# A change to a kernel

A Trainium2 kernel in raw Bass for eight cores. Each change is traced through the code before it is run; then its result is given, and at the end why.

## The inputs

From the reference program:

~~~python
D_MODEL = 1024
BATCH = 1
SEQ = 512
DEPTH = 1
MEM_LEN = 256
N_BRANCH = 3
CONV_WIDTH = D_MODEL // 2
CONV_TAPS = 3
SSM_WIDTH = D_MODEL // 2
SSM_GROUP = 16
SSM_GROUPS = SSM_WIDTH // SSM_GROUP
SSM_STATE = 64
XATTN_HEADS = 4
XATTN_HEAD_DIM = 128
XATTN_WIDTH = XATTN_HEADS * XATTN_HEAD_DIM
D_FF = 4 * D_MODEL
GATE_COLS = N_BRANCH * D_MODEL
IN_COLS = GATE_COLS + 3 * CONV_WIDTH + SSM_WIDTH + XATTN_WIDTH
ALPHA = (2.0 * DEPTH) ** 0.25
BETA = (8.0 * DEPTH) ** -0.25
LN_EPS = 1e-5
DT_MIN = 1e-3
DT_MAX = 1e-1
kernel_name = "hybrid_gated_conv_s5_xattn_deepnorm"
~~~

The reference program's inputs, by name, type and shape, before any split over the cores:

~~~text
x: float32 [1, 512, 1024]
mem: float32 [1, 256, 1024]
w_in: float32 [1, 1024, 5632]
b_gate: float32 [1, 3072]
conv_w: float32 [1, 3, 512]
w_conv_out: float32 [1, 512, 1024]
ssm_lam_re: float32 [1, 32, 64]
ssm_lam_im: float32 [1, 32, 64]
ssm_log_dt: float32 [1, 32]
ssm_b_re: float32 [1, 32, 64, 16]
ssm_b_im: float32 [1, 32, 64, 16]
ssm_c_re: float32 [1, 32, 16, 64]
ssm_c_im: float32 [1, 32, 16, 64]
ssm_d: float32 [1, 512]
w_glu: float32 [1, 512, 2048]
w_kv: float32 [1, 1024, 1024]
w_xattn_out: float32 [1, 512, 1024]
w_out: float32 [1, 1024, 1024]
ln1_g: float32 [1, 1024]
ln1_b: float32 [1, 1024]
w_up: float32 [1, 1024, 4096]
b_up: float32 [1, 4096]
w_down: float32 [1, 4096, 1024]
b_down: float32 [1, 1024]
ln2_g: float32 [1, 1024]
ln2_b: float32 [1, 1024]
~~~

## The kernel

This version passes the check below. Parts that the changes do not touch are left out, as marked.

~~~python
import math
from collections import namedtuple
from contextlib import ExitStack
import numpy as np
import concourse.bass as bass
from concourse import mybir
F32 = mybir.dt.float32
F32R = mybir.dt.float32r
I32 = mybir.dt.int32
ALU = mybir.AluOpType
ACT = mybir.ActivationFunctionType
AX = mybir.AxisListType
CORES = 8
P = 128
S, D, M = 512, 1024, 256
OWN = S // CORES
PREFIX = S - OWN
HALF = D // 2
KD = D // P
CW = D // 2
CB = CW // P
HEADS = CB
MT = M // P
GCH, NST = 16, 64
PAIRS = CW // GCH // 2
BP = PAIRS // CB
CHUNK = P
CHUNKS = S // CHUNK
LAST0 = 3 * CHUNK
OWN0 = PREFIX
D_FF = 4 * D
FP = D_FF // D
ALPHA = 2.0 ** 0.25
EPS = 1e-5
SCALE = float(P) ** -0.5
GATE_COLS = 3 * D
CONV_COL, U_COL, Q_COL = GATE_COLS, GATE_COLS + 3 * CW, GATE_COLS + 4 * CW
UNIT = 2048
SLOTS = 10
PARTS = [("x0", 1), ("u0", 1), ("x1", 1), ("u1", 1), ("ch", 4), ("g0", 4), ("g1", 4), ("bq", 4), ("mem", 1), ("kv", 4),
         ("g2", 4), ("conv", 2), ("xo", 2), ("glub", 2), ("glua", 2), ("out", 4), ("up", 4 * FP), ("down", 4 * FP)]
FIRST = {}
N_UNITS = 0
# ... lines 44 to 46 left out
U_ROOM, MEM_ROOM, KV_ROOM = SLOTS, SLOTS + 1, SLOTS + 3
ROOMS = {FIRST["glub"]: U_ROOM, FIRST["glua"]: MEM_ROOM, FIRST["glua"] + 1: MEM_ROOM + 1, FIRST["up"] + 4: KV_ROOM}
N_PLACES = SLOTS + len(ROOMS)
PLACE = []
# ... lines 51 to 54 left out
HALF_UNIT = UNIT // 2
SPLIT_BUFS = 3
SPLIT_UNITS = [FIRST["u1"]] + [FIRST["ch"] + i for i in range(4)] + [FIRST["kv"] + i for i in range(4)]
N_DVE_HALVES = 2 * 5
BU_AT = 4
DIRECT = [n for n in range(N_UNITS) if n not in SPLIT_UNITS + [FIRST["x0"], FIRST["x1"], FIRST["mem"]]]
def used(n):
    return DIRECT.index(n) + 1
def half_of(name, kt):
    if name == "u1":
        return kt // 2
    return 2 * SPLIT_UNITS.index(FIRST[name]) + kt
LAM_RE, LAM_IM, LOG_DT = 0, PAIRS, 2 * PAIRS
B_RE = 3 * PAIRS
B_IM = B_RE + PAIRS * GCH
D_SKIP = B_IM + PAIRS * GCH
TAPS = D_SKIP + CB
B_UP = TAPS + 3 * CB
IDENT = B_UP + D_FF // P
STEPS = IDENT + P
N_PARAMS = STEPS + CHUNK
B_DOWN, LN_ROWS = 6, 8
BIAS_ROWS = 16
UNREAD = {ACT.Exp: 41, ACT.Gelu_apprx_tanh: 42, ACT.Sigmoid: 43, ACT.Sqrt: 44}
MAGIC = 1.5 * 2.0 ** 23
LOG2E = 1.0 / math.log(2.0)
LN2_HI, LN2_LO = 0.693359375, math.log(2.0) - 0.693359375
TWO_PI_1 = 6.28125
TWO_PI_2 = round((2 * math.pi - TWO_PI_1) * 2 ** 19) / 2.0 ** 19
TWO_PI_3 = 2 * math.pi - TWO_PI_1 - TWO_PI_2
ANGLE_MAX = 1.0e5
TURN = 2 * 3.1415925
DT, MAG, ANG, TURNS, T1, T2, T3, T4, KR, KI, RDEN, A128R, A128I, A64R, A64I = range(15)
SIN, COS = range(2)
SEMAPHORES = """
    rates_in params_in c_in bias_in
    unit_used half_used hi_ready lo_ready kv_lo u0_hi u0_lo x_hi x_lo xo_ready mem_hi mem_lo
    u_out k_out k_T kT_out v_out bt_done bt_out uo_T uo_out e_done e_out m_done m_read acc_used
    c_out cz_ready cz_T conv_read z_ready bq_out bq_T bqT_out bu_done bu_read
    gates_out scores_done neg_max exps_done probs_ready probs_T pT_out o_done o_out
    states_ready y_done y_ready ys_ready gb_out merged m_T mT_out
    gain_done gain_out ln_stats ln_mixed var_ready sd_ready x1_ready x1_T x1T_out
    hpre_ready h_T relu_act h_ready result_ready
    angles sines bd_ready powers_ready mag_ready zeros_ready quarter_ready alpha_ready mixers_ready c_ready
    dve_chain pool_chain
""".split()
def build(nc, xu_in, xT_in, mem_in, units_in, params_in, c_in, bias_in, out):
    with ExitStack() as stack:
        def sbuf(name, *dims, dt=F32):
            return stack.enter_context(nc.sbuf_tensor(name, [P, *dims], dt))
        def two_turns(first, then, n):
            with nc.sbuf_tensor(first, [P, n], F32R) as parts:
                pass
            return parts, sbuf(then, n)
        def part(region, at, *dims):
            n = int(np.prod(dims))
            flat = region[:, at:at + n]
            if len(dims) == 1:
                return flat
            names = "abcd"[:len(dims)]
            return flat.rearrange(f"p ({' '.join(names)}) -> p {' '.join(names)}", **dict(zip(names[1:], dims[1:])))
        KS = KD // 2
        W1 = PAIRS * (OWN + 1)
        N_DECAYS = 4 * W1
# ... lines 119 to 126 left out
        params = sbuf("params", N_PARAMS)
        biases = sbuf("biases", HALF)
        xo = sbuf("xo", KD, OWN)
        bd_room = sbuf("bd_room", 2 * PAIRS * 2 * GCH)
# ... lines 131 to 138 left out
        small = sbuf("small", 64)
        alpha_I = sbuf("alpha_I", P)
        ps = stack.enter_context(nc.psum_tensor("ps", [P, 8, 512], F32))
        xh, xl = (part(x_parts, i * KS * S, KS, S) for i in range(2))
        x3h, x3l = (part(x_parts, 2 * KS * S + i * KS * P, KS, P) for i in range(2))
        E = [part(x_room, c * PAIRS * CHUNK, PAIRS, CHUNK) for c in range(2)]
# ... lines 145 to 152 left out
        u0_parts = w_hi[SPLIT_BUFS - 1], w_lo[SPLIT_BUFS - 1]
        late = iter(np.cumsum([0, 4 * HALF, 2 * M, 2 * MT * P, HEADS * OWN, CB * OWN, 2 * CW // 2, 2 * CW, 2 * HALF]))
        gains = part(split_room, next(late), 4, HALF)
        probs = part(split_room, next(late), 2, M)
        pT = part(split_room, next(late), 2 * MT, P)
# ... lines 158 to 160 left out
        C = part(split_room, next(late), 2, PAIRS, 2 * GCH)
        sg23 = part(split_room, next(late), 2, HALF)
        sg = [sg01[:, 0, :], sg01[:, 1, :], sg23[:, 0, :], sg23[:, 1, :]]
        u = part(u_room, 0, CHUNKS, CW)
# ... lines 165 to 169 left out
        turn_r, turn_i, run_r = (part(powers, i * W1, PAIRS, OWN + 1) for i in range(3))
        mm = part(powers, 0, 3, HALF)
        mT, x1, res = (part(powers, (3 + i) * HALF, HALF) for i in range(3))
        tmp64, kT = part(bu_room, 0, PAIRS, OWN), part(bu_room, PAIRS * OWN, HEADS, M)
        angle = [part(x_room, 2 * KS * (S + P), PAIRS, CHUNK), pw[1]]
        late_phases = [part(kv_room, c * PAIRS * (CHUNK - OWN - 1), PAIRS, CHUNK - OWN - 1) for c in range(2)]
        phase_r, phase_i = (phases[:, c, :, 1:] for c in (COS, SIN))
        Bd = part(bd_room, 0, 2, PAIRS, 2 * GCH).rearrange("p c q (g e) -> p c q g e", g=2)
        bq_rows, bqT = (part(bd_room, i * CW, CW) for i in range(2))
        BT = part(bu_room, 0, 2, CB, P)
        b_tmp = part(bu_room, 0, 4, PAIRS, GCH)
        uOwn = part(uo_room, 0, CW)
        cy = part(uo_room, 0, 2, CB, OWN)
        c_rows, cz_rows = (part(bu_room, 2 * CB * P + i * CW, CW) for i in range(2))
        ident, steps = (params[:, c:c + P] for c in (IDENT, STEPS))
        avg, diff = mixers[:, 0, :], mixers[:, 1, :]
        nmax, rmax, rsum, rinv = (small[:, 2 * i:2 * i + 2] for i in range(4))
        bn6, mv, mix = small[:, 8:14], small[:, 14:16], small[:, 16:19]
        ve, sd, ry, rt = (small[:, 20 + i:21 + i] for i in range(4))
        eps = small[:, 24:26]
        quarter = small[:, 26:28]
        s = namedtuple("Semaphores", SEMAPHORES)(*[stack.enter_context(nc.semaphore(n)) for n in SEMAPHORES])
        def several(name, n):
            return [stack.enter_context(nc.semaphore(f"{name}{i}")) for i in range(n)]
        unit_in, first_in = several("unit_in", N_PLACES), several("first_in", 2)
        last_in, out_in = several("last_in", 5), several("out_in", 2)
        U_BANK, C_BANK, H_BANK, CZ_BANK, UO_BANK, BT_BANK = 0, 4, 5, 4, 0, (0, 1)
        E_BANK, M_BANK, BU_BANK, B_BANK, Q_BANK, BQT_BANK = (0, 1), (2, 4), 2, 6, 7, 0
        K_BANK, V_BANK, KT_BANK, S_BANK, PT_BANK, O_BANK = (1, 6), (7, 0), (1, 7), 0, 7, 0
        GATE_BANK, YA_BANK, Y_BANK, YC_BANK, GA_BANK, GB_BANK = (6, 5, 5), 2, 3, 4, 5, 1
        MT_BANK, OUT_BANK, GAIN_BANK, LN_BANK, X1T_BANK = 7, 6, (0, 3, 4, 0), (7, 1), 5
        UP_BANK, HT_BANK, DOWN_BANK = (0, 1, 3, 6), ((7, 5), (4, 0)), 2
        def bank(i):
            return ps[:, i, :]
        def states_of(first, n):
            return ps[:, first:first + 2, :].rearrange("p a n -> p (a n)").rearrange("p (q n) -> p q n", n=n)[:, 0:PAIRS, :]
        def bu_of(c):
            return ps[:, BU_BANK:BU_BANK + BP, c * CB * OWN:(c + 1) * CB * OWN].rearrange("p a (b t) -> p b a t", t=OWN)
        def by_pair(a):
            return a.rearrange("p (b a) t -> p b a t", a=BP)
        def raw_half(n, i):
            return places[PLACE[n]][:, i * HALF_UNIT:(i + 1) * HALF_UNIT]
        def first_x(i):
            return places[i][:, 0:HALF_UNIT].rearrange("p (t n) -> p t n", n=S)
        def first_w(i):
            return places[i][:, HALF_UNIT:UNIT]
        def first_x_cols(cols):
            return ring[:, 0:2, 0:HALF_UNIT].rearrange("p a (t n) -> p a t n", n=S)[:, :, :, cols]
        def by_load(a):
            return a.rearrange("p (a t) n -> p a t n", a=2)
        def raw_kts(n, cols):
            return places[PLACE[n]].rearrange("p (t n) -> p t n", n=cols)
        def landed(engine, n):
            if n in (FIRST["x0"], FIRST["u0"]):
                engine.wait_ge(first_in[0], 16)
                engine.wait_ge(first_in[1], 16)
            else:
                engine.wait_ge(unit_in[PLACE[n]], 16 * PLACE[2:n + 1].count(PLACE[n]))
        block = stack.enter_context(nc.Block())
        @block.tensor
        def _(pe):
            def unit(n):
                landed(pe, n)
                return places[PLACE[n]]
            def transpose(dst, src):
                return pe.transpose(dst, src, ident)
            def own_x(kt):
                return xo[:, kt, :]
            def mm3(dst, lhs, rhs, start, stop):
                pe.matmul(dst, lhs[0], rhs[0], start=start, stop=False)
                pe.matmul(dst, lhs[0], rhs[1], start=False, stop=False)
                return pe.matmul(dst, lhs[1], rhs[0], start=False, stop=stop)
            def split_half(i):
                if i < N_DVE_HALVES:
                    pe.wait_ge(s.lo_ready, i + 1)
                else:
                    pe.wait_ge(s.kv_lo, i - N_DVE_HALVES + 1)
                return w_hi[i % SPLIT_BUFS], w_lo[i % SPLIT_BUFS]
            def cut(parts, at):
                return [a[:, at] for a in parts]
            def halves(b, rows, w, start, stop):
                for h in range(2):
                    last = pe.matmul(ps[h * OWN:(h + 1) * OWN, b, :], rows, w[:, h * HALF:(h + 1) * HALF], start=start, stop=stop)
                return last
            def add_rows(b, row, start, stop):
                for h in range(2):
                    last = pe.matmul(ps[h * OWN:(h + 1) * OWN, b, :], ident[:, row + h:row + h + 1].broadcast_to([P, OWN]), biases[:],
                                     start=start, stop=stop)
                return last
            def stream(name, b, rows, kts, first=0, bias=None, start=True, end=True):
                if bias is not None:
                    add_rows(b, bias, True, False)
                for kt in range(kts):
                    n = FIRST[name] + first + kt // 2
                    if n == N_UNITS - 1 and kt % 2:
                        for i in range(2):
                            pe.wait_ge(last_in[3 + i], 16)
                            cols = slice(i * HALF // 2, (i + 1) * HALF // 2)
                            w = raw_half(n, 1)[:, i * HALF:(i + 1) * HALF]
                            for h in range(2):
                                last = pe.matmul(ps[h * OWN:(h + 1) * OWN, b, cols], rows(kt), w[:, h * HALF // 2:(h + 1) * HALF // 2],
                                                 start=False, stop=i == 1)
                        last.then_inc(s.unit_used, 1)
                        return last
                    if n >= N_UNITS - 2:
                        pe.wait_ge(last_in[kt - kts + 4], 16)
                        w = raw_half(n, kt % 2)
                    else:
                        w = unit(n)[:, (kt % 2) * D:(kt % 2 + 1) * D]
                    last = halves(b, rows(kt), w, kt == 0 and start and bias is None, kt == kts - 1 and end)
                    if kt % 2:
                        last.then_inc(s.unit_used, 1)
                return last
            pe.wait_ge(first_in[0], 16)
            for kt in range(KS // 2):
                x_rows = first_x(0)[:, kt, :]
                w = first_w(0)[:, kt * CW:(kt + 1) * CW]
                for a in range(CHUNKS):
                    pe.matmul(bank(U_BANK + a), x_rows[:, a * P:(a + 1) * P], w, start=kt == 0, stop=False)
            pe.wait_ge(s.x_lo, 1)
            pe.wait_ge(s.u0_lo, 1)
            for kt in range(KS // 2):
                for a in range(CHUNKS):
                    last = mm3(bank(U_BANK + a), (x0h[:, kt, a * P:(a + 1) * P], x0l[:, kt, a * P:(a + 1) * P]),
                               cut(u0_parts, slice(kt * CW, (kt + 1) * CW)), False, False)
            last.then_inc(s.unit_used, 1)
            for kt in range(KS):
                if kt % 2 == 0:
                    pe.wait_ge(s.x_lo, kt // 2 + 2)
                    w = split_half(half_of("u1", kt))
                for a in range(CHUNKS):
                    last = mm3(bank(U_BANK + a), (xh[:, kt, a * P:(a + 1) * P], xl[:, kt, a * P:(a + 1) * P]),
                               cut(w, slice(kt % 2 * CW, (kt % 2 + 1) * CW)), False, kt == KS - 1)
                if kt % 2:
                    last.then_inc(s.half_used, 1)
# ... lines 305 to 348 left out
            for kt in range(KD):
# ... lines 350 to 355 left out
                if kt % 2:
                    last.then_inc(s.unit_used, 1)
            pe.wait_ge(s.bq_out, 2)
            pe.wait_ge(s.bt_out, 2)
# ... lines 360 to 407 left out
            def read_out(first, end):
                for q in range(first, end):
                    b, at = divmod(q, BP)
                    dst = ps[at * 2 * GCH:(at + 1) * 2 * GCH, Y_BANK, b * OWN:(b + 1) * OWN]
                    pe.matmul(dst, C[:, 0, q, :], state_r[:, q, :], start=True, stop=False)
                    last = pe.matmul(dst, C[:, 1, q, :], state_i[:, q, :], start=False, stop=True)
                return last
# ... lines 415 to 429 left out
            def gain_rows(i):
                add_rows(GAIN_BANK[i], LN_ROWS + 2 * i, True, True).then_inc(s.gain_done, 1)
            for i in range(2):
                gain_rows(i)
            pe.wait_ge(s.merged, 1)
            for i in range(4):
                last = transpose(ps[:, MT_BANK, i * P:(i + 1) * P], mm[:, 0, i * P:(i + 1) * P])
            last.then_inc(s.m_T, 1)
            gain_rows(2)
            pe.wait_ge(s.mT_out, 1)
            pe.wait_ge(s.alpha_ready, 1)
            def tile_of(rows, kt):
                h, nb = divmod(kt, 4)
                return rows[:, nb * P + h * OWN:nb * P + (h + 1) * OWN]
            stream("out", OUT_BANK, lambda kt: tile_of(mT, kt), 2, end=False)
            for kt in range(KD):
                h, j = divmod(kt, KD // 2)
                pe.matmul(ps[h * OWN:(h + 1) * OWN, OUT_BANK, j * P:(j + 1) * P], own_x(kt), alpha_I[:], start=False, stop=False)
            stream("out", OUT_BANK, lambda kt: tile_of(mT, kt + 2), KD - 2, first=1, start=False)
            add_rows(DOWN_BANK, B_DOWN, True, False)
            def mix_stats(n):
                pe.wait_ge(s.mixers_ready, 3)
                pe.matmul(ps[:, LN_BANK[n], 0:2], avg, eps, start=True, stop=False)
                pe.wait_ge(s.ln_stats, n + 1)
                pe.matmul(ps[:, LN_BANK[n], 0:2], avg, mv, start=False, stop=True)
                pe.matmul(ps[:, LN_BANK[n], 2:3], diff, mv[:, 0:1], start=True, stop=True).then_inc(s.ln_mixed, 1)
            mix_stats(0)
            pe.wait_ge(s.gain_out, 1)
            gain_rows(3)
            for i in range(4):
                pe.wait_ge(s.x1_ready, i // 2 + 1)
                last = transpose(ps[:, X1T_BANK, i * P:(i + 1) * P], x1[:, i * P:(i + 1) * P])
            last.then_inc(s.x1_T, 1)
            pe.matmul(bank(DOWN_BANK), alpha_I[:], x1, start=False, stop=False)
            pe.wait_ge(s.x1T_out, 1)
            pe.wait_ge(s.gain_out, 4)
            def turn_up(p):
                pe.wait_ge(s.hpre_ready, p + 1)
                if p >= 2:
                    pe.wait_ge(s.h_ready, p - 1)
                for i in range(4):
                    last = transpose(ps[:, HT_BANK[p % 2][i // 2], (i % 2) * P:(i % 2 + 1) * P], hpre[:, p % 2, i * P:(i + 1) * P])
                last.then_inc(s.h_T, 1)
            def up(p):
                stream("up", UP_BANK[p], lambda kt: tile_of(x1T, kt), KD, first=4 * p)
            def down(p):
                pe.wait_ge(s.h_ready, p + 1)
                return stream("down", DOWN_BANK, lambda kt: tile_of(hT[:, p], kt), KD, first=4 * p, start=False, end=p == FP - 1)
            up(0)
            for p in range(1, FP):
# ... lines 480 to 487 left out
        def _(sp):
            def freed(n):
                if n in DIRECT:
                    sp.wait_ge(s.unit_used, used(n))
                if n in SPLIT_UNITS:
                    i = 2 * (SPLIT_UNITS.index(n) + 1)
                    sp.wait_ge(s.lo_ready if i <= N_DVE_HALVES else s.kv_lo, i if i <= N_DVE_HALVES else i - N_DVE_HALVES)
                if n in (FIRST["x0"], FIRST["u0"]):
                    sp.wait_ge(s.unit_used, used(FIRST["u0"]))
                if n in (FIRST["x0"], FIRST["u0"], FIRST["x1"]):
                    sp.wait_ge(s.xo_ready, 2)
                    sp.wait_ge(s.x_lo, 4)
# ... lines 500 to 505 left out
            for n in range(2, N_UNITS):
# ... lines 507 to 522 left out
                if n >= N_UNITS - 2:
                    cuts = (0, D, 2 * D) if n == N_UNITS - 2 else (0, D, D + HALF, 2 * D)
                    for i in range(len(cuts) - 1):
                        at = slice(cuts[i], cuts[i + 1])
                        sp.dma_start(places[PLACE[n]][:, at], src[:, at]).then_inc(last_in[i + 2 * (n - N_UNITS + 2)], 16)
                else:
                    sp.dma_start(places[PLACE[n]], src).then_inc(unit_in[PLACE[n]], 16)
                if n == FIRST["u1"]:
                    sp.dma_start(params[:, B_RE:], params_in[:, B_RE:]).then_inc(s.params_in, 16)
            for i in range(2):
                sp.wait_ge(s.result_ready, i + 1)
                half = slice(i * HALF // 2, (i + 1) * HALF // 2)
                sp.dma_start(out[:, half], res[:, half]).then_inc(out_in[i], 16)
            for i in range(2):
                sp.wait_ge(out_in[i], 16)
        @block.gpsimd
        def _(pool):
            links = [0]
            def link(ins):
                ins.then_inc(s.pool_chain, 1)
                links[0] += 1
                pool.wait_ge(s.pool_chain, links[0])
            pool.memset(quarter[:, SIN:SIN + 1], 0.0).then_inc(s.quarter_ready, 1)
            pool.memset(quarter[:, COS:COS + 1], TURN / 4).then_inc(s.quarter_ready, 1)
            pool.memset(biases[:], 0.0).then_inc(s.zeros_ready, 1)
            pool.memset(bd_room[:], 0.0).then_inc(s.bd_ready, 1)
            pool.wait_ge(s.bd_ready, 1)
            pool.memset(u[OWN:P, CHUNKS - 1, :], 0.0).then_inc(s.bd_ready, 1)
            pool.wait_ge(s.bd_ready, 2)
            pool.wait_ge(s.u0_hi, 1)
            pool.tensor_tensor(u0_parts[1], first_w(1), u0_parts[0].bitcast(F32), ALU.subtract).then_inc(s.u0_lo, 1)
            landed(pool, FIRST["x0"])
            pool.tensor_copy(by_load(xo[:, 0:KS, :]), first_x_cols(slice(OWN0, S))).then_inc(s.xo_ready, 1)
            landed(pool, FIRST["x1"])
            pool.tensor_copy(xo[:, KS:KD, :], raw_kts(FIRST["x1"], S)[:, :, OWN0:]).then_inc(s.xo_ready, 1)
            pool.wait_ge(s.params_in, 16)
            pool.tensor_scalar(alpha_I[:], ident, ALPHA, None, ALU.mult).then_inc(s.alpha_ready, 1)
            pool.wait_ge(s.m_done, 1)
            link(pool.tensor_copy(mags, sm[:, MAG, :].unsqueeze(2).broadcast_to([P, PAIRS, OWN + 1])))
# ... lines 562 to 572 left out
            link(pool.tensor_scalar(avg, avg, 0.5, None, ALU.mult))
            pool.tensor_tensor(diff, ident, avg, ALU.subtract).then_inc(s.mixers_ready, 1)
            pool.memset(eps[:, 0:1], 0.0).then_inc(s.mixers_ready, 1)
            pool.memset(eps[:, 1:2], EPS).then_inc(s.mixers_ready, 1)
        @block.scalar
        def _(act):
            act.wait_ge(s.zeros_ready, 1)
            act.dma_start(biases[0:BIAS_ROWS], bias_in).then_inc(s.bias_in, 16)
            def copy(dst, src, done):
                act.activation(dst, src, ACT.Copy).then_inc(done, 1)
            def load_table(func):
                unread = UNREAD[func]
                act.activation(small[:, unread:unread + 1], ident[:, 0:1], func)
            def split_hi(first, end):
                for i in range(first, end):
                    n = SPLIT_UNITS[i // 2]
                    if i % 2 == 0:
                        landed(act, n)
                    if i >= SPLIT_BUFS:
                        act.wait_ge(s.half_used, i - SPLIT_BUFS + 1)
                    copy(w_hi[i % SPLIT_BUFS], raw_half(n, i % 2), s.hi_ready)
# ... lines 594 to 602 left out
            copy(by_load(x3h), first_x_cols(slice(LAST0, S)), s.x_hi)
            act.wait_ge(s.unit_used, used(FIRST["u0"]))
            split_hi(2, N_DVE_HALVES)
            act.wait_ge(s.half_used, half_of("u1", KS - 1) + 1)
# ... lines 607 to 614 left out
            for i, (c, turns) in enumerate(((SIN, TURN), (COS, -TURN))):
                act.wait_ge(s.angles, i + 1)
                act.activation(phases[:, c], angle[c][:, :, 0:OWN + 1], ACT.Sin, bias=quarter[:, c:c + 1], scale=turns).then_inc(s.sines, 1)
                act.activation(late_phases[c], angle[c][:, :, OWN + 1:], ACT.Sin, bias=quarter[:, c:c + 1], scale=turns).then_inc(s.sines, 1)
            def gate(g):
                act.wait_ge(s.unit_used, used(FIRST[f"g{g}"] + 3))
                act.activation(sg[g], bank(GATE_BANK[g]), ACT.Sigmoid).then_inc(s.gates_out, 1)
            gate(0)
            gate(1)
# ... lines 624 to 627 left out
            for c in range(2):
                act.wait_ge(s.bt_done, c + 1)
                copy(BT[:, c].rearrange("p b n -> p (b n)"), bank(BT_BANK[c]), s.bt_out)
            act.wait_ge(s.unit_used, used(FIRST["bq"] + 3))
            copy(bq_rows[:, 0:CW // 2], ps[:, B_BANK, 0:CW // 2], s.bq_out)
            copy(bq_rows[:, CW // 2:CW], ps[:, Q_BANK, 0:CW // 2], s.bq_out)
            split_hi(N_DVE_HALVES, N_DVE_HALVES + 1)
            act.wait_ge(s.bq_T, 1)
            copy(bqT, bank(BQT_BANK), s.bqT_out)
            split_hi(N_DVE_HALVES + 1, N_DVE_HALVES + SPLIT_BUFS)
            split_hi(N_DVE_HALVES + SPLIT_BUFS, 2 * len(SPLIT_UNITS))
            act.wait_ge(s.half_used, 2 * len(SPLIT_UNITS))
            act.dma_start(c_in_rows, c_in).then_inc(s.c_in, 16)
            for mt in range(MT):
                copy(k_rows[:, mt, :], bank(K_BANK[mt]), s.k_out)
            for mt in range(MT):
                copy(v[:, mt, :], bank(V_BANK[mt]), s.v_out)
            act.wait_ge(s.k_T, 1)
            for i in range(2):
                copy(kT[:, 2 * i:2 * i + 2, :].rearrange("p h m -> p (h m)"), bank(KT_BANK[i]), s.kT_out)
            act.wait_ge(s.params_in, 16)
            load_table(ACT.Exp)
            act.wait_ge(s.neg_max, 1)
            for nb in range(2):
                act.activation(probs[:, nb, :], ps[:, S_BANK, nb * M:(nb + 1) * M], ACT.Exp, bias=nmax[:, nb:nb + 1], scale=SCALE,
                               accum_out=rsum[:, nb:nb + 1]).then_inc(s.exps_done, 1)
            gate(2)
            act.wait_ge(s.probs_T, 1)
            copy(pT.rearrange("p a n -> p (a n)"), bank(PT_BANK), s.pT_out)
            act.wait_ge(s.o_done, 1)
            copy(oT.rearrange("p h t -> p (h t)"), ps[:, O_BANK, 0:HEADS * OWN], s.o_out)
            load_table(ACT.Gelu_apprx_tanh)
            act.wait_ge(s.y_ready, CB)
            act.activation(ysT, cy[:, 0], ACT.Gelu_apprx_tanh).then_inc(s.ys_ready, 1)
            load_table(ACT.Sigmoid)
            act.wait_ge(s.unit_used, used(FIRST["glub"] + 1))
            act.activation(sg[3], bank(GB_BANK), ACT.Sigmoid).then_inc(s.gb_out, 1)
            def gain_copy(i):
                act.wait_ge(s.gain_done, i + 1)
                copy(gains[:, i, :], bank(GAIN_BANK[i]), s.gain_out)
            gain_copy(0)
            gain_copy(1)
            act.wait_ge(s.m_T, 1)
            copy(mT, bank(MT_BANK), s.mT_out)
            load_table(ACT.Sqrt)
            gain_copy(2)
            def sqrt_var(n):
                act.wait_ge(s.var_ready, n + 1)
                act.activation(sd, ve, ACT.Sqrt).then_inc(s.sd_ready, 1)
            sqrt_var(0)
            gain_copy(3)
            act.wait_ge(s.x1_T, 1)
            copy(x1T, bank(X1T_BANK), s.x1T_out)
            def copy_up(p):
                act.wait_ge(s.unit_used, used(FIRST["up"] + 4 * p + 3))
                if p >= 2:
                    act.wait_ge(s.h_T, p - 1)
                copy(hpre[:, p % 2, :], bank(UP_BANK[p]), s.hpre_ready)
            def relu_up(p):
                act.wait_ge(s.h_T, p + 1)
                if p:
                    act.wait_ge(s.h_ready, p)
                for nb in range(2):
                    for h in range(2):
                        at = nb * P + h * OWN
                        c = B_UP + p * KD + 4 * h + nb
                        act.activation(relu[:, at:at + OWN], ps[:, HT_BANK[p % 2][0], at:at + OWN], ACT.Relu,
                                       bias=params[:, c:c + 1]).then_inc(s.relu_act, 1)
            copy_up(0)
# ... lines 697 to 702 left out
        def _(dve):
            links = [0]
            def link(ins):
                ins.then_inc(s.dve_chain, 1)
                links[0] += 1
                dve.wait_ge(s.dve_chain, links[0])
            def tt(dst, a, b, op):
                link(dve.tensor_tensor(dst, a, b, op))
            def sv(i):
                return sm[:, i, :]
            def vexp(dst, src):
                c, n, r, bits = sv(T1), sv(T2), sv(T3), smi[:]
                link(dve.tensor_scalar(c, src, -104.0, 89.0, ALU.max, ALU.min))
# ... lines 716 to 727 left out
            dve.wait_ge(s.x_hi, 1)
            dve.tensor_tensor(x0l, first_x(1), x0h.bitcast(F32), ALU.subtract).then_inc(s.x_lo, 1)
            dve.wait_ge(s.rates_in, 16)
            vexp(sv(DT), ld)
# ... lines 732 to 737 left out
            link(dve.tensor_scalar(sv(TURNS), sv(ANG), 1.0 / (2 * math.pi), None, ALU.mult))
            def split_lo(first, end, done=s.lo_ready):
                for i in range(first, end):
                    dve.wait_ge(s.hi_ready, i + 1)
                    dve.tensor_tensor(w_lo[i % SPLIT_BUFS], raw_half(SPLIT_UNITS[i // 2], i % 2), w_hi[i % SPLIT_BUFS].bitcast(F32),
                                      ALU.subtract).then_inc(done, 1)
            def split_kv(first, end):
                split_lo(N_DVE_HALVES + first, N_DVE_HALVES + end, s.kv_lo)
            for i in range(2):
                dve.wait_ge(s.x_hi, i + 2)
                dve.tensor_tensor(xl[:, 2 * i:2 * i + 2, :], raw_kts(FIRST["x1"], S)[:, 2 * i:2 * i + 2, :],
                                  xh[:, 2 * i:2 * i + 2, :].bitcast(F32), ALU.subtract).then_inc(s.x_lo, 1)
                split_lo(i, i + 1)
            dve.wait_ge(s.x_hi, 4)
            dve.tensor_tensor(by_load(x3l), first_x_cols(slice(LAST0, S)), by_load(x3h.bitcast(F32)), ALU.subtract).then_inc(s.x_lo, 1)
            dve.wait_ge(s.params_in, 16)
            table = [P, PAIRS, CHUNK]
# ... lines 755 to 757 left out
            split_lo(2, 3)
            dve.tensor_tensor(angle[SIN], angle[SIN], angle[COS], ALU.subtract).then_inc(s.angles, 1)
            dve.wait_ge(s.angles, 1)
            dve.scalar_tensor_tensor(angle[COS], angle[SIN], -1.0, angle[SIN], ALU.mult, ALU.max).then_inc(s.angles, 1)
            split_lo(3, N_DVE_HALVES)
            dve.wait_ge(s.c_out, 1)
            dve.tensor_tensor(cz_rows, c_rows, bank(H_BANK), ALU.mult).then_inc(s.cz_ready, 1)
            tt(sv(T4), lr, sv(DT), ALU.mult)
            vexp(sv(MAG), sv(T4))
# ... lines 767 to 774 left out
            for c, out_c in ((SIN, 1), (COS, 0)):
                link(dve.tensor_tensor(pw[out_c][:, :, 0:OWN + 1], pw[0][:, :, 0:OWN + 1], phases[:, c], ALU.mult))
                link(dve.tensor_tensor(pw[out_c][:, :, OWN + 1:], pw[0][:, :, OWN + 1:], late_phases[c], ALU.mult))
            dve.memset(small[:, 40:41], 0.0).then_inc(s.powers_ready, 1)
            dve.wait_ge(s.cz_T, 1)
            czT = bank(CZ_BANK).rearrange("p (b t) -> p b t", t=P)
# ... lines 781 to 827 left out
            def split_mem():
                landed(dve, FIRST["mem"])
                dve.wait_ge(s.half_used, half_of("ch", KD - 1) + 1)
                for i in range(2):
                    at = slice(i * KS, (i + 1) * KS)
                    dve.tensor_copy(mem_h[:, at, :], raw_kts(FIRST["mem"], M)[:, at, :]).then_inc(s.mem_hi, 1)
                for i in range(2):
                    dve.wait_ge(s.mem_hi, i + 1)
                    at = slice(i * KS, (i + 1) * KS)
                    dve.tensor_tensor(mem_l[:, at, :], raw_kts(FIRST["mem"], M)[:, at, :], mem_h[:, at, :].bitcast(F32),
                                      ALU.subtract).then_inc(s.mem_lo, 1)
            dve.wait_ge(s.m_done, 1)
            mr, mi = (states_of(M_BANK[c], CHUNKS * GCH).rearrange("p q (a c) -> p q a c", c=GCH) for c in range(2))
# ... lines 841 to 882 left out
            def flat(a):
                return a.rearrange("p q t -> p (q t)")
# ... lines 885 to 891 left out
            tt(tr, ri, phase_r, ALU.mult)
            dve.tensor_tensor(state_r, state_r, tmp64, ALU.subtract)
            dve.scalar_tensor_tensor(state_i, ti, -1.0, tr, ALU.mult, ALU.subtract).then_inc(s.states_ready, 1)
            dve.wait_ge(s.scores_done, 1)
            link(dve.tensor_reduce(rmax, bank(S_BANK).rearrange("p (a m) -> p a m", m=M), axis=AX.X, op=ALU.max))
            dve.tensor_scalar(nmax, rmax, -SCALE, None, ALU.mult).then_inc(s.neg_max, 1)
            dve.wait_ge(s.exps_done, 2)
# ... lines 899 to 903 left out
                dve.scalar_tensor_tensor(cy[:, 0, b, :], uT[:, b, :], params[:, D_SKIP + b:D_SKIP + b + 1],
                                         ps[:, Y_BANK, b * OWN:(b + 1) * OWN], ALU.mult, ALU.add).then_inc(s.y_ready, 1)
            m0, m1, m2 = (mm[:, i, :] for i in range(3))
            dve.wait_ge(s.unit_used, used(FIRST["conv"] + 1))
            dve.wait_ge(s.gates_out, 3)
            dve.wait_ge(s.y_done, 1)
            tt(m0, bank(YA_BANK), sg[0], ALU.mult)
            dve.wait_ge(s.unit_used, used(FIRST["xo"] + 1))
            tt(m1, bank(YC_BANK), sg[2], ALU.mult)
            tt(m0, m0, m1, ALU.add)
            dve.wait_ge(s.gb_out, 1)
            tt(m1, sg[1], sg[3], ALU.mult)
            dve.wait_ge(s.unit_used, used(FIRST["glua"] + 1))
            tt(m2, bank(GA_BANK), m1, ALU.mult)
            dve.tensor_tensor(m0, m0, m2, ALU.add).then_inc(s.merged, 1)
            def norm(n, row, gain, dst, done, pieces):
                link(dve.bn_stats(bn6, row))
                dve.bn_aggr(mv, bn6).then_inc(s.ln_stats, 1)
                dve.wait_ge(s.ln_mixed, n + 1)
                link(dve.tensor_copy(mix, ps[:, LN_BANK[n], 0:3]))
                dve.scalar_tensor_tensor(ve, mix[:, 2:3], mix[:, 2:3], mix[:, 1:2], ALU.mult, ALU.add).then_inc(s.var_ready, 1)
                link(dve.scalar_tensor_tensor(dst, row, mix[:, 0:1], gains[:, gain, :], ALU.subtract, ALU.mult))
                dve.wait_ge(s.var_ready, n + 1)
                dve.wait_ge(s.sd_ready, n + 1)
                link(dve.reciprocal(ry, sd))
                link(dve.scalar_tensor_tensor(rt, ry, ry, ve, ALU.mult, ALU.mult))
                link(dve.tensor_scalar(rt, rt, -0.5, 1.5, ALU.mult, ALU.add))
                tt(ry, ry, rt, ALU.mult)
                for i in range(pieces):
                    at = slice(i * HALF // pieces, (i + 1) * HALF // pieces)
                    dve.scalar_tensor_tensor(dst[:, at], dst[:, at], ry, gains[:, gain + 1, at], ALU.mult, ALU.add).then_inc(done, 1)
            dve.wait_ge(s.unit_used, used(FIRST["out"] + 3))
            dve.wait_ge(s.gain_out, 2)
            norm(0, bank(OUT_BANK), 0, x1, s.x1_ready, 2)
            for p in range(FP):
                dve.wait_ge(s.h_T, p + 1)
                if p:
                    dve.wait_ge(s.h_ready, p)
                for nb in range(2):
                    for h in range(2):
                        at = nb * P + h * OWN
                        c = B_UP + p * KD + 4 * h + 2 + nb
                        link(dve.tensor_scalar(relu[:, 2 * P + at:2 * P + at + OWN], ps[:, HT_BANK[p % 2][1], at:at + OWN],
                                               params[:, c:c + 1], 0.0, ALU.add, ALU.max))
                dve.wait_ge(s.relu_act, 4 * (p + 1))
                dve.tensor_tensor(hT[:, p, :], relu, relu, ALU.mult).then_inc(s.h_ready, 1)
            dve.wait_ge(s.unit_used, used(N_UNITS - 1))
            norm(1, bank(DOWN_BANK), 2, res, s.result_ready, 2)
def layout(x, mem, w_in, b_gate, conv_w, w_conv_out, ssm_lam_re, ssm_lam_im, ssm_log_dt, ssm_b_re, ssm_b_im, ssm_c_re,
           ssm_c_im, ssm_d, w_glu, w_kv, w_xattn_out, w_out, ln1_g, ln1_b, w_up, b_up, w_down, b_down, ln2_g, ln2_b):
    def k_units(w, per, cols):
        return w.reshape(-1, per, P, cols).transpose(0, 2, 1, 3).reshape(-1, P, UNIT)
    win = w_in[0]
    ch = win[:, CONV_COL + CW:CONV_COL + 3 * CW]
    bq = np.concatenate([win[:, CONV_COL:CONV_COL + CW], win[:, Q_COL:Q_COL + CW]], axis=1)
    gates = [win[:, g * D:(g + 1) * D] for g in range(3)]
    wide = [ch, gates[0], gates[1], bq, w_kv[0], gates[2], w_conv_out[0], w_xattn_out[0], w_glu[0][:, D:2 * D], w_glu[0][:, 0:D],
            w_out[0]] + [w_up[0][:, p * D:(p + 1) * D] for p in range(FP)] + [w_down[0]]
    units = np.concatenate([k_units(win[:, U_COL:U_COL + CW], UNIT // CW, CW)] + [k_units(w, UNIT // D, D) for w in wide])
    last = units[-1, :, D:].reshape(P, 2, 2, HALF // 2).transpose(0, 2, 1, 3).reshape(P, D)
    units = np.concatenate([units[:-1], np.concatenate([units[-1:, :, :D], last[None]], axis=2)])
    def states(a):
        return a.reshape(PAIRS, 2, NST, -1).transpose(1, 2, 0, 3).reshape(P, -1)
    log_dt = np.broadcast_to(ssm_log_dt[0].reshape(2 * PAIRS, 1), (2 * PAIRS, NST))
    ssm = np.concatenate([states(a) for a in (ssm_lam_re[0], ssm_lam_im[0], log_dt, ssm_b_re[0], ssm_b_im[0])], axis=1)
    c_rows = np.stack([w[0].reshape(PAIRS, 2, GCH, NST).transpose(1, 3, 0, 2) for w in (ssm_c_re, ssm_c_im)], axis=2)
    vec = np.concatenate([ssm_d[0].reshape(CB, P).T, conv_w[0].reshape(3 * CB, P).T, b_up[0].reshape(D_FF // P, P).T], axis=1)
    params = np.concatenate([ssm, vec, np.eye(P), np.tile(np.arange(CHUNK), (P, 1))], axis=1).astype(np.float32)
    bias = np.concatenate([a[0].reshape(-1, HALF) for a in (b_gate, b_down, ln1_g, ln1_b, ln2_g, ln2_b)])
    shared = dict(mem=mem[0].T.reshape(KD, P, M).transpose(1, 0, 2).reshape(P, UNIT), units=units[1:], params=params,
                  c=c_rows.reshape(P, 2, PAIRS, GCH), bias=bias)
    shared = {k: np.ascontiguousarray(a) for k, a in shared.items()}
    first = units[0]
    padded = np.concatenate([np.zeros((PREFIX, D), np.float32), x[0]])
    own = []
    for core in range(CORES):
        window = padded[core * OWN:core * OWN + S]
        window = np.concatenate([window[i:min(i + CHUNK, PREFIX)][::-1] for i in range(0, PREFIX, CHUNK)] + [window[PREFIX:S]])
        xT = window.T.reshape(2, KD // 2, P, S).transpose(0, 2, 1, 3).reshape(2, P, 2, HALF_UNIT)
        xu = np.concatenate([xT[0].transpose(1, 0, 2), first.reshape(P, 2, HALF_UNIT).transpose(1, 0, 2)], axis=2)
        own.append(dict(xu=np.ascontiguousarray(xu), xT=np.ascontiguousarray(xT[1].reshape(P, UNIT))))
    return shared, own
def program(nc, shapes):
    aps = {f"{name}_in": nc.dram_tensor(f"in_{name}", list(shape), F32, kind="ExternalInput").ap() for name, shape in shapes.items()}
    out = nc.dram_tensor("out", [P, HALF], F32, kind="ExternalOutput").ap()
    build(nc, **aps, out=out)
# ... lines 990 to 1001 left out
    rows = [result.results[core]["out"].reshape(2, OWN, HALF).transpose(1, 0, 2).reshape(OWN, D) for core in range(CORES)]
    return np.concatenate(rows)[None]
~~~

## The check

Each version is built for the chip and then run in the instruction-level simulator with its race detector on. The run must end, and the outputs must be finite and agree with the reference within bounds. A version can fail by a data race, a semaphore race, a deadlock, NaN or inf, wrong values, a read of memory that it has not written, or a refusal by the build. The simulator fills memory that was never written with NaN and refuses most reads of bytes that still belong to an earlier tile.

## Change 1, to the kernel above

~~~diff
--- before.py
+++ after.py
@@ -93,7 +93,7 @@
     c_out cz_ready cz_T conv_read z_ready bq_out bq_T bqT_out bu_done bu_read
     gates_out scores_done neg_max exps_done probs_ready probs_T pT_out o_done o_out
     states_ready y_done y_ready ys_ready gb_out merged m_T mT_out
-    gain_done gain_out ln_stats ln_mixed var_ready sd_ready x1_ready x1_T x1T_out
+    gain_done gain_out cols_done ln_stats ln_mixed var_ready sd_ready x1_ready x1_T x1T_out
     hpre_ready h_T relu_act h_ready result_ready
     angles sines bd_ready powers_ready mag_ready zeros_ready quarter_ready alpha_ready mixers_ready c_ready
     dve_chain pool_chain
@@ -184,7 +184,7 @@
         ident, steps = (params[:, c:c + P] for c in (IDENT, STEPS))
         avg, diff = mixers[:, 0, :], mixers[:, 1, :]
         nmax, rmax, rsum, rinv = (small[:, 2 * i:2 * i + 2] for i in range(4))
-        bn6, mv, mix = small[:, 8:14], small[:, 14:16], small[:, 16:19]
+        bn6, mv, mix = small[:, 48:60], small[:, 14:16], small[:, 16:19]
         ve, sd, ry, rt = (small[:, 20 + i:21 + i] for i in range(4))
         eps = small[:, 24:26]
         quarter = small[:, 26:28]
@@ -198,7 +198,7 @@
         K_BANK, V_BANK, KT_BANK, S_BANK, PT_BANK, O_BANK = (1, 6), (7, 0), (1, 7), 0, 7, 0
         GATE_BANK, YA_BANK, Y_BANK, YC_BANK, GA_BANK, GB_BANK = (6, 5, 5), 2, 3, 4, 5, 1
         MT_BANK, OUT_BANK, GAIN_BANK, LN_BANK, X1T_BANK = 7, 6, (0, 3, 4, 0), (7, 1), 5
-        UP_BANK, HT_BANK, DOWN_BANK = (0, 1, 3, 6), ((7, 5), (4, 0)), 2
+        UP_BANK, HT_BANK, DOWN_BANK = (0, 1, 3, 1), ((7, 5), (4, 0)), (2, 6)
         def bank(i):
             return ps[:, i, :]
         def states_of(first, n):
@@ -248,6 +248,12 @@
             def cut(parts, at):
                 return [a[:, at] for a in parts]
             def halves(b, rows, w, start, stop):
+                if b is DOWN_BANK:
+                    for h in range(2):
+                        for i in range(2):
+                            at = h * HALF + i * HALF // 2
+                            last = pe.matmul(ps[h * OWN:(h + 1) * OWN, b[i], 0:HALF // 2], rows, w[:, at:at + HALF // 2], start=start, stop=stop)
+                    return last
                 for h in range(2):
                     last = pe.matmul(ps[h * OWN:(h + 1) * OWN, b, :], rows, w[:, h * HALF:(h + 1) * HALF], start=start, stop=stop)
                 return last
@@ -264,12 +270,11 @@
                     if n == N_UNITS - 1 and kt % 2:
                         for i in range(2):
                             pe.wait_ge(last_in[3 + i], 16)
-                            cols = slice(i * HALF // 2, (i + 1) * HALF // 2)
                             w = raw_half(n, 1)[:, i * HALF:(i + 1) * HALF]
                             for h in range(2):
-                                last = pe.matmul(ps[h * OWN:(h + 1) * OWN, b, cols], rows(kt), w[:, h * HALF // 2:(h + 1) * HALF // 2],
-                                                 start=False, stop=i == 1)
-                        last.then_inc(s.unit_used, 1)
+                                last = pe.matmul(ps[h * OWN:(h + 1) * OWN, b[i], 0:HALF // 2], rows(kt), w[:, h * HALF // 2:(h + 1) * HALF // 2],
+                                                 start=False, stop=True)
+                            last.then_inc(s.cols_done, 1)
                         return last
                     if n >= N_UNITS - 2:
                         pe.wait_ge(last_in[kt - kts + 4], 16)
@@ -446,7 +451,6 @@
                 h, j = divmod(kt, KD // 2)
                 pe.matmul(ps[h * OWN:(h + 1) * OWN, OUT_BANK, j * P:(j + 1) * P], own_x(kt), alpha_I[:], start=False, stop=False)
             stream("out", OUT_BANK, lambda kt: tile_of(mT, kt + 2), KD - 2, first=1, start=False)
-            add_rows(DOWN_BANK, B_DOWN, True, False)
             def mix_stats(n):
                 pe.wait_ge(s.mixers_ready, 3)
                 pe.matmul(ps[:, LN_BANK[n], 0:2], avg, eps, start=True, stop=False)
@@ -460,7 +464,12 @@
                 pe.wait_ge(s.x1_ready, i // 2 + 1)
                 last = transpose(ps[:, X1T_BANK, i * P:(i + 1) * P], x1[:, i * P:(i + 1) * P])
             last.then_inc(s.x1_T, 1)
-            pe.matmul(bank(DOWN_BANK), alpha_I[:], x1, start=False, stop=False)
+            for i, b in enumerate(DOWN_BANK):
+                cols = slice(i * HALF // 2, (i + 1) * HALF // 2)
+                for h in range(2):
+                    pe.matmul(ps[h * OWN:(h + 1) * OWN, b, 0:HALF // 2], ident[:, B_DOWN + h:B_DOWN + h + 1].broadcast_to([P, OWN]),
+                              biases[:, cols], start=True, stop=False)
+                pe.matmul(ps[:, b, 0:HALF // 2], alpha_I[:], x1[:, cols], start=False, stop=False)
             pe.wait_ge(s.x1T_out, 1)
             pe.wait_ge(s.gain_out, 4)
             def turn_up(p):
@@ -664,7 +673,8 @@
             act.activation(sg[3], bank(GB_BANK), ACT.Sigmoid).then_inc(s.gb_out, 1)
             def gain_copy(i):
                 act.wait_ge(s.gain_done, i + 1)
-                copy(gains[:, i, :], bank(GAIN_BANK[i]), s.gain_out)
+                scale = 1.0 if i % 2 else -0.5
+                act.activation(gains[:, i, :], bank(GAIN_BANK[i]), ACT.Copy, scale=scale).then_inc(s.gain_out, 1)
             gain_copy(0)
             gain_copy(1)
             act.wait_ge(s.m_T, 1)
@@ -916,25 +926,29 @@
             dve.wait_ge(s.unit_used, used(FIRST["glua"] + 1))
             tt(m2, bank(GA_BANK), m1, ALU.mult)
             dve.tensor_tensor(m0, m0, m2, ALU.add).then_inc(s.merged, 1)
-            def norm(n, row, gain, dst, done, pieces):
-                link(dve.bn_stats(bn6, row))
+            def stats(i, cols):
+                link(dve.bn_stats(bn6[:, 6 * i:6 * i + 6], cols))
+            def norm(n, rows, gain, dst, done, pieces):
                 dve.bn_aggr(mv, bn6).then_inc(s.ln_stats, 1)
                 dve.wait_ge(s.ln_mixed, n + 1)
                 link(dve.tensor_copy(mix, ps[:, LN_BANK[n], 0:3]))
                 dve.scalar_tensor_tensor(ve, mix[:, 2:3], mix[:, 2:3], mix[:, 1:2], ALU.mult, ALU.add).then_inc(s.var_ready, 1)
-                link(dve.scalar_tensor_tensor(dst, row, mix[:, 0:1], gains[:, gain, :], ALU.subtract, ALU.mult))
+                by_bank = [a.rearrange("p (i n) -> p i n", i=2) for a in (dst, gains[:, gain, :])]
+                link(dve.scalar_tensor_tensor(by_bank[0], rows, mix[:, 0:1], by_bank[1], ALU.subtract, ALU.mult))
                 dve.wait_ge(s.var_ready, n + 1)
                 dve.wait_ge(s.sd_ready, n + 1)
                 link(dve.reciprocal(ry, sd))
                 link(dve.scalar_tensor_tensor(rt, ry, ry, ve, ALU.mult, ALU.mult))
-                link(dve.tensor_scalar(rt, rt, -0.5, 1.5, ALU.mult, ALU.add))
-                tt(ry, ry, rt, ALU.mult)
+                link(dve.scalar_tensor_tensor(ry, rt, -3.0, ry, ALU.add, ALU.mult))
                 for i in range(pieces):
                     at = slice(i * HALF // pieces, (i + 1) * HALF // pieces)
                     dve.scalar_tensor_tensor(dst[:, at], dst[:, at], ry, gains[:, gain + 1, at], ALU.mult, ALU.add).then_inc(done, 1)
             dve.wait_ge(s.unit_used, used(FIRST["out"] + 3))
             dve.wait_ge(s.gain_out, 2)
-            norm(0, bank(OUT_BANK), 0, x1, s.x1_ready, 2)
+            x1_rows = bank(OUT_BANK).rearrange("p (i n) -> p i n", i=2)
+            for i in range(2):
+                stats(i, x1_rows[:, i, :])
+            norm(0, x1_rows, 0, x1, s.x1_ready, 2)
             for p in range(FP):
                 dve.wait_ge(s.h_T, p + 1)
                 if p:
@@ -947,8 +961,10 @@
                                                params[:, c:c + 1], 0.0, ALU.add, ALU.max))
                 dve.wait_ge(s.relu_act, 4 * (p + 1))
                 dve.tensor_tensor(hT[:, p, :], relu, relu, ALU.mult).then_inc(s.h_ready, 1)
-            dve.wait_ge(s.unit_used, used(N_UNITS - 1))
-            norm(1, bank(DOWN_BANK), 2, res, s.result_ready, 2)
+            for i in range(2):
+                dve.wait_ge(s.cols_done, i + 1)
+                stats(i, ps[:, DOWN_BANK[i], 0:HALF // 2])
+            norm(1, ps[:, DOWN_BANK[0]:DOWN_BANK[1] + 1:DOWN_BANK[1] - DOWN_BANK[0], 0:HALF // 2], 2, res, s.result_ready, 2)
 def layout(x, mem, w_in, b_gate, conv_w, w_conv_out, ssm_lam_re, ssm_lam_im, ssm_log_dt, ssm_b_re, ssm_b_im, ssm_c_re,
            ssm_c_im, ssm_d, w_glu, w_kv, w_xattn_out, w_out, ln1_g, ln1_b, w_up, b_up, w_down, b_down, ln2_g, ln2_b):
     def k_units(w, per, cols):
~~~

### Trace

**Step 1, inventory.**
- The semaphore list gains `cols_done`.
- `bn6` moves from `small[:, 8:14]` to `small[:, 48:60]`, 12 columns.
- `UP_BANK` becomes (0, 1, 3, 1) and `DOWN_BANK` becomes the tuple (2, 6).
- `halves` gets a branch for the tuple: four 256-column matmuls, half i to bank `b[i]`.
- The last piece of `stream` writes `b[i]` and increments `cols_done` twice in place of one `unit_used`.
- `add_rows(DOWN_BANK, ...)` goes. The bias and `alpha_I` matmuls are written per bank after `x1_T`.
- `gain_copy` scales gains 0 and 2 by -0.5.
- `norm` loses its `bn_stats` to `stats`, takes `rows` as [P, 2, 256], and folds the last two Newton steps into one.
- The callers run two `stats` each. The second pair waits on `cols_done`.

**Step 2, names and space.** `small` has 64 columns. Printed users are nmax to rinv 0:8, mv 14:16, mix 16:19, ve to rt 20:24, eps 24:26, quarter 26:28, 40, and 41 to 44. Columns 48:60 meet none of them. The list holds about 100 names and the arrays add 14+2+5+2, so one more semaphore stays under the 256 on the core, of which some are reserved.

**Step 3, bank 6 handed from OUT to DOWN.** Can PE overwrite bank 6 while VectorE still reads x1's sums? Readers are two `bn_stats` (linked) and the linked `scalar_tensor_tensor(by_bank[0], rows, ...)`. Only later do the pieces increment `x1_ready`. PE runs `pe.wait_ge(s.x1_ready, i // 2 + 1)`, which reaches 2 at i=2, before its first new write to bank 6. That wait closes it. Bank 2's former reader is `tt(m0, bank(YA_BANK), ...)`, ahead of `merged`, for which PE waits before the transposes of `mm`.

**Step 4, initial sums.** For bank 2, h=0 starts on partitions 0 to 63 and h=1 on 64 to 127. The Trainium skill's PSUM page says the clear covers the bank times the written quadrants, so h=1 leaves quadrants 0 and 1 alone. The `alpha_I` matmul with start False then adds on all 128 partitions, columns 0:256. Bank 6 repeats this with columns 256:512 of `biases` and `x1`. Columns 6 and 7 of `ident` pick the two `b_down` rows, so each piece lands where it should. `x1` is complete at `x1_ready` 2, and `alpha_ready` was waited for earlier.

**Step 5, the streams.** `b is DOWN_BANK` compares one captured tuple object, so it is true for every `down`. No `bias` is given, so `add_rows` never sees the tuple.
- p=0, kt=0: start is False. The w columns are 0, 256 for h=0 and 512, 768 for h=1, going to banks 2, 6, 2, 6, width 256.
- p=3, kt=4 to 6 wait `last_in[0]` to `last_in[2]`; `raw_half` is 1024 wide, so the same four slices fit.
- p=3, kt=7: i=0 waits `last_in[3]`; w is columns 0:512 holding (h0, h1) of output quarter 0. `layout` permutes `reshape(P, 2, 2, HALF // 2).transpose(0, 2, 1, 3)` into i-then-h, which agrees. Bank 2 is written and `cols_done` is 1. i=1 waits `last_in[4]`, writes bank 6 and gives 2.

**Step 6, the lost `unit_used`.** Who else needed the last count? The only printed waiter for `used(N_UNITS - 1)` was the VectorE line now removed. `freed` concerns units whose place is reused, and nothing follows the last unit. The left-out loader lines are not guessed at.

**Step 7, early reading of bank 2.** After `cols_done` 1 VectorE reads `ps[:, 2, 0:256]` while PE writes bank 6. The banks differ, so no collision arises. The h=0 matmul is covered by the h=1 increment, since the skill's TensorE page says matmuls complete in program order. The final two-bank read follows `cols_done` 2. PE's remaining writes go to LN bank 1, outside 2 and 6.

**Step 8, bank 1 used twice by `up`.** Could `up(3)` write bank 1 before ScalarE's `copy_up(1)` has read it? That copy increments `hpre_ready` to 2, and `turn_up(1)` waits for 2. The body of `for p in range(1, FP)` is left out (lines 480 to 487). The counts of `unit_used` follow unit order, all up units before down units, and a loop starting at 1 after `up(0)` suits `up(p)` beside `turn_up(p-1)`, putting `turn_up(1)` at trip 2. That placement is inferred, so some risk remains here.

Then bank 1 as `LN_BANK[1]`: `mix_stats(1)` is reachable only for sums made after `down(3)`, which waits `h_ready` 4. That needs `h_T` 4, hence `turn_up(3)` and `hpre_ready` 4, the reading of bank 1. The exact place of the mix call is also left out. Before the change bank 1 had the same double role with p=1.

**Step 9, statistics.** Each half gives 6 values over 256 columns, at bn6 0:6 and 6:12, both linked before `bn_aggr`. Both halves have equal counts, so mean and variance over 512 come out as before. `bn_aggr` now takes a flat 12-wide operand; the Trainium skill does not say whether a three-dimensional form is required, but the layout is contiguous groups of six. norm(1)'s writes to bn6 follow norm(0)'s `bn_aggr`, whose completion is known through `ln_stats` and `ln_mixed`.

**Step 10, operands of `norm`.** `x1_rows` is [P, 2, 256] in bank 6. For n=1 the slice is 2:7:4, giving banks 2 and 6, the same shape as dst and gains split with i=2. One tensor input is PSUM and the other SBUF, which the PSUM page permits, and partitions stay in dim 0. The skill's advanced page allows one instruction to read several PSUM banks. The stepped slice is a plain access pattern of step 4×512.

**Step 11, arithmetic.** Old factor: ry(1.5 - 0.5 t). New: (t - 3)·ry = -2 times it. Gains 0 and 2 carry -0.5, giving product 1; gains 1 and 3, the additive rows, keep 1.0. The in-place ry reads and writes the same element, with `link` on both sides. ScalarE computes func(scale·in + bias), so Copy with -0.5 is legal. gains 2 and 3 reach norm(1) through PE's `gain_out` 4 and `h_T`.

**Step 12, forecast.** No fault follows from the printed lines. The riskiest new access is `up(3)` into bank 1, ordered by `turn_up(1)`'s wait on `hpre_ready` if it stands before `up(3)`, as the unit order suggests. Next comes PE's start on bank 6, closed by `pe.wait_ge(s.x1_ready, i // 2 + 1)`. Smaller doubts are the flat 12-wide `bn_aggr` and the stepped bank slice. The expected result is a pass.

Verdict before the run: it passes the check (chance of passing: 86 in 100).

### Result

The version passed the check. It also gave the right result on a Trainium2 chip.

## Why change 1 passed

A near version failed with a data race:

~~~text
RaceCondition: Single-core race (core 0)
WRITE(small) without proper synchronization with prior op WRITE(small) which is Activation instruction #70, but this WRITE is only synchronized with Activation instructions through #69.
Prior Instruction I-1323 : ACT Activation out=[dt.float32@small_set+44:[[64, 128], [1, 1]]] in=[dt.float32@params_set+608:[[864, 128], [1, 1]], 0, 1, 0] func=ActivationFunctionType.Sqrt 
Current Instruction I-1722 : DVE BNStats wait:S[gain_out]>=2 out=[dt.float32@small_set+44:[[64, 128], [1, 6]]] in=[dt.float32@ps_set+3072:[[4096, 128], [1, 256]]]  update:S[dve_chain]++1
~~~

From that version to this one (the hunks that bear on the fault; 3 others are left out):

~~~diff
--- before.py
+++ after.py
@@ -185,5 +185,5 @@
         avg, diff = mixers[:, 0, :], mixers[:, 1, :]
         nmax, rmax, rsum, rinv = (small[:, 2 * i:2 * i + 2] for i in range(4))
-        bn6, mv, mix = small[:, 44:56], small[:, 14:16], small[:, 16:19]
+        bn6, mv, mix = small[:, 48:60], small[:, 14:16], small[:, 16:19]
         ve, sd, ry, rt = (small[:, 20 + i:21 + i] for i in range(4))
         eps = small[:, 24:26]
@@ -199,5 +199,5 @@
         GATE_BANK, YA_BANK, Y_BANK, YC_BANK, GA_BANK, GB_BANK = (6, 5, 5), 2, 3, 4, 5, 1
         MT_BANK, OUT_BANK, GAIN_BANK, LN_BANK, X1T_BANK = 7, 6, (0, 3, 4, 0), (7, 1), 5
-        UP_BANK, HT_BANK, DOWN_BANK = (0, 1, 3, 6), ((7, 5), (4, 0)), 2
+        UP_BANK, HT_BANK, DOWN_BANK = (0, 1, 3, 1), ((7, 5), (4, 0)), (2, 6)
         def bank(i):
             return ps[:, i, :]
@@ -249,4 +249,10 @@
                 return [a[:, at] for a in parts]
             def halves(b, rows, w, start, stop):
+                if b is DOWN_BANK:
+                    for h in range(2):
+                        for i in range(2):
+                            at = h * HALF + i * HALF // 2
+                            last = pe.matmul(ps[h * OWN:(h + 1) * OWN, b[i], 0:HALF // 2], rows, w[:, at:at + HALF // 2], start=start, stop=stop)
+                    return last
                 for h in range(2):
                     last = pe.matmul(ps[h * OWN:(h + 1) * OWN, b, :], rows, w[:, h * HALF:(h + 1) * HALF], start=start, stop=stop)
@@ -265,8 +271,7 @@
                         for i in range(2):
                             pe.wait_ge(last_in[3 + i], 16)
-                            cols = slice(i * HALF // 2, (i + 1) * HALF // 2)
                             w = raw_half(n, 1)[:, i * HALF:(i + 1) * HALF]
                             for h in range(2):
-                                last = pe.matmul(ps[h * OWN:(h + 1) * OWN, b, cols], rows(kt), w[:, h * HALF // 2:(h + 1) * HALF // 2],
+                                last = pe.matmul(ps[h * OWN:(h + 1) * OWN, b[i], 0:HALF // 2], rows(kt), w[:, h * HALF // 2:(h + 1) * HALF // 2],
                                                  start=False, stop=True)
                             last.then_inc(s.cols_done, 1)
@@ -461,5 +465,10 @@
                 last = transpose(ps[:, X1T_BANK, i * P:(i + 1) * P], x1[:, i * P:(i + 1) * P])
             last.then_inc(s.x1_T, 1)
-            pe.matmul(bank(DOWN_BANK), alpha_I[:], x1, start=False, stop=False)
+            for i, b in enumerate(DOWN_BANK):
+                cols = slice(i * HALF // 2, (i + 1) * HALF // 2)
+                for h in range(2):
+                    pe.matmul(ps[h * OWN:(h + 1) * OWN, b, 0:HALF // 2], ident[:, B_DOWN + h:B_DOWN + h + 1].broadcast_to([P, OWN]),
+                              biases[:, cols], start=True, stop=False)
+                pe.matmul(ps[:, b, 0:HALF // 2], alpha_I[:], x1[:, cols], start=False, stop=False)
             pe.wait_ge(s.x1T_out, 1)
             pe.wait_ge(s.gain_out, 4)
@@ -954,6 +964,6 @@
             for i in range(2):
                 dve.wait_ge(s.cols_done, i + 1)
-                stats(bank(DOWN_BANK), i)
-            norm(1, bank(DOWN_BANK), 2, res, s.result_ready, 2)
+                stats(i, ps[:, DOWN_BANK[i], 0:HALF // 2])
+            norm(1, ps[:, DOWN_BANK[0]:DOWN_BANK[1] + 1:DOWN_BANK[1] - DOWN_BANK[0], 0:HALF // 2], 2, res, s.result_ready, 2)
 def layout(x, mem, w_in, b_gate, conv_w, w_conv_out, ssm_lam_re, ssm_lam_im, ssm_log_dt, ssm_b_re, ssm_b_im, ssm_c_re,
            ssm_c_im, ssm_d, w_glu, w_kv, w_xattn_out, w_out, ln1_g, ln1_b, w_up, b_up, w_down, b_down, ln2_g, ln2_b):
~~~

The place most easily broken is `bn6` in `small`. ScalarE's `load_table(ACT.Sqrt)` writes the unread column `UNREAD[ACT.Sqrt]` = 44. It is issued after the `mT` copy and signals nothing.

The near version had `bn6 = small[:, 44:56]`. Its message pairs that Sqrt write, Activation #70 at `small_set+44`, with the first `BNStats`, which writes columns 44 to 49. VectorE was ordered only through Activation #69, likely the `mT` copy reached through `mT_out` and the out units' `unit_used`. `gain_out` >= 2 is earlier still.

With `small[:, 48:60]` the two halves write 48:54 and 54:60, clear of 41 to 44, so no wait is needed. The rule comes from the message and the code: two engines' writes to one address need an ordering.

The rest of the diff removes another risk. In the near version `cols_done` 1 let VectorE read half of bank 2 while PE wrote its other half. The PSUM page calls that a collision even at disjoint columns. The near run stopped before it, so this fault is not run. Here the halves lie in banks 2 and 6, and PE enters bank 6 only after `pe.wait_ge(s.x1_ready, i // 2 + 1)` reaches 2.

The trace in hindsight. Step 2 decided it: it lists "41 to 44" and finds 48:60 clear, though it does not say that the table loads are unsignalled. Step 7 closes the bank risk. False, step 2: "The list holds about 100 names"; it holds 84, and with 14+2+5+2 = 23 the total is 107, still under the 256 on the core, of which some are reserved. Step 8 rests on the left-out loop body and infers where `turn_up(1)` stands; step 6 leaves the loader's missing lines alone. The pass settles, for these runs, that the flat 12-wide `bn_aggr`, the stepped bank slice and bank 1's reuse by `up(3)` are accepted and give right values; the chip run agrees on the values.

To carry over. When a scratch slice in a shared SBUF tile is moved or widened, list every column other engines write there, including the never-read outputs of table-loading activations that increment no semaphore. When a reader is let in after half of a PSUM result, check that the other half is in another bank or another quadrant.
